# A change to a kernel

A Trainium2 kernel in raw Bass for eight cores. Each change is traced through the code before it is run; then its result is given, and at the end why.

## The inputs

From the reference program:

~~~python
D_MODEL = 1024
BATCH = 4
SEQ = 4096
DEPTH = 1
GRID_W = 64
HEAD_DIM = 64
N_NA_HEADS = D_MODEL // 128
NA_WIDTH = N_NA_HEADS * HEAD_DIM
WIN_H = 8
WIN_W = 16
N_FOURIER_GROUPS = 4
FOURIER_WIDTH = D_MODEL // 2
FOURIER_GROUP_DIM = FOURIER_WIDTH // N_FOURIER_GROUPS
IN_WIDTH = 3 * NA_WIDTH + FOURIER_WIDTH + 2 * D_MODEL
D_FF = 4 * D_MODEL
N_MOD = 6
EPS = 1e-6
def setup_inputs(seed: int = 0) -> dict:
    key = jax.random.key(seed)
    ks = jax.random.split(key, 18)
    f32 = jnp.float32
    def nrm(k, shape, fan_in):
        return jax.random.normal(k, shape, f32) * (fan_in ** -0.5)
    L = DEPTH
    return {
        "x": jax.random.normal(ks[0], (BATCH, SEQ, D_MODEL), f32),
        "c": jax.random.normal(ks[1], (BATCH, D_MODEL), f32),
        "norm1_w": 1.0 + 0.05 * jax.random.normal(ks[2], (L, D_MODEL), f32),
        "norm2_w": 1.0 + 0.05 * jax.random.normal(ks[3], (L, D_MODEL), f32),
        "w_ada": nrm(ks[4], (L, D_MODEL, N_MOD * D_MODEL), D_MODEL) * 0.5,
        "b_ada": 0.02 * jax.random.normal(ks[5], (L, N_MOD * D_MODEL), f32),
        "w_in": nrm(ks[6], (L, D_MODEL, IN_WIDTH), D_MODEL),
        "b_in": 0.02 * jax.random.normal(ks[7], (L, IN_WIDTH), f32),
        "q_norm_w": 1.0 + 0.05 * jax.random.normal(ks[8], (L, HEAD_DIM), f32),
        "k_norm_w": 1.0 + 0.05 * jax.random.normal(ks[9], (L, HEAD_DIM), f32),
        "rpb": 0.1 * jax.random.normal(ks[10], (L, N_NA_HEADS, 2 * WIN_H - 1, 2 * WIN_W - 1), f32),
        "w_na_out": nrm(ks[11], (L, NA_WIDTH, D_MODEL), NA_WIDTH),
        "w_fn_out": nrm(ks[12], (L, FOURIER_WIDTH, D_MODEL), FOURIER_WIDTH),
        "b_fn_out": 0.02 * jax.random.normal(ks[13], (L, D_MODEL), f32),
        "w_o": nrm(ks[14], (L, D_MODEL, D_MODEL), D_MODEL),
        "w_mlp_in": nrm(ks[15], (L, D_MODEL, D_FF), D_MODEL),
        "w_mlp_out": nrm(ks[16], (L, D_FF, D_MODEL), D_FF),
    }
~~~

## The kernel

This version passes the check below. Parts that the changes do not touch are left out, as marked.

~~~python
import contextlib
import numpy as np
import ml_dtypes
import concourse.bass as bass
import concourse.mybir as mybir
from concourse.bass_utils import run_bass_kernel_spmd
F32 = mybir.dt.float32
BF16 = mybir.dt.bfloat16
AF = mybir.ActivationFunctionType
ALU = mybir.AluOpType
AX = mybir.AxisListType
EPS = 1e-6
KB = 1024
# ... lines 14 to 20 stand in the diff
    qkv = [(kind, idx) for idx in range(4) for kind in "qkv"]
    fold = [x for i in range(8) for x in (qkv[i], ("w", i))] + [("b", 0)] + qkv[8:]
    last = ["q0", "k0", "v0", "q1", "k1", "v1", "q2", "k2", "m0", "q3", "k3", "v2", "K0", "K1", "V0", "K2", "K3", "m1",
            "V1", "v3"]
    groups = [["q0", "q1", "q2", "k0", "q3", "k1", "v0", "k2", "v1", "k3", "v2", "v3"],
              [kind + str(idx) for kind, idx in fold], [kind + str(idx) for kind, idx in qkv], last]
    order = [(g, name) for g, names in enumerate(groups) for name in names]
# ... lines 28 to 31 left out
    for g, pairs in enumerate([((0, 2), (4, 3)), ((0, 4), (9, 5)), ((0, 6), (4, 7)), ((0, 8), (7, 9), (13, 10))]):
        for at, q in pairs:
            i = base[g] + at
            put(i, "S", 2 * q)
            put(i + 1, "S", 2 * q + 1)
# ... lines 37 to 45 left out
    for p in range(len(order) + LAG):
        steps += inject.get(p, [])
        if p < len(order):
# ... lines 49 to 51 left out
            steps.append(("P", p, kind, idx, o, j if kind in "qk" else -1, o not in seen))
# ... lines 53 to 59 left out
def filler():
# ... lines 61 to 63 left out
    for M in range(8):
        b = 2 + 11 * M
        if M < 6:
            fill[b + 1].append(("S", 22 + 2 * M))
            fill[b + 4].append(("S", 23 + 2 * M))
            fill[b + 6].append(("L", 11 + M))
            fill[b + 7].append(("D", 11 + M))
        for t, h, at in ((0, 0, 1), (0, 1, 3), (1, 0, 7), (1, 1, 9)):
            fill[b + at].append(("V", M, t, h, 0))
            fill[b + at + 1].append(("V", M, t, h, 1))
        for t, e, at in ((0, 0, 6), (0, 1, 7), (1, 0, 11), (1, 1, 12)):
# ... lines 75 to 85 left out
def build_program():
    nc = bass.Bass("TRN2", target_bir_lowering=False)
    def din(name, shape, dt=F32):
        return nc.dram_tensor(name, list(shape), dt, kind="ExternalInput").ap()
# ... lines 90 to 96 left out
    btab_d = din("btab", [128, 8 * BT_HEAD])
# ... lines 98 to 119 left out
    PROJ = [s for s in STEPS if s[0] == "P"]
# ... lines 121 to 129 left out
    ITEMS = [(lp, h) for lp in range(16) for h in range(8)]
    FILL = filler()
    STEPS16 = [(qt, tb) for qt in range(4) for tb in range(4)]
    BEG, END, EVA, EVD = {}, {}, {}, {}
    def use_ends(key, by_act):
        END[key] = len(END) + 1
        if by_act:
            EVA[key] = len(EVA) + 1
        else:
            EVD[key] = len(EVD) + 1
    for it in range(129):
        for f in FILL[it]:
            if f[0] == "V":
                if f[4] == 0:
                    BEG[f[:4]] = len(BEG)
                else:
                    use_ends(f[:4], True)
            elif f[0] in "TXmZ":
                BEG[f] = len(BEG)
                use_ends(f, f[0] == "X" and f[3] == 1)
        if it < 128 and it % 8 == 3 and it >= 8 or it == 127:
            BEG[("att", it // 8 - 1 if it < 127 else 15)] = len(BEG)
            use_ends(("att", it // 8 - 1 if it < 127 else 15), False)
    AT = {n: key for key, n in BEG.items()}
    es = contextlib.ExitStack()
    with es:
        arena = es.enter_context(nc.sbuf_tensor("arena", [128, ARENA_BYTES // 2], BF16))
        PS_all = es.enter_context(nc.psum_tensor("ps_all", [128, 4096], F32))
        def sem(name):
            return es.enter_context(nc.semaphore(name))
        def V(off, shape, dt):
            n = int(np.prod(shape[1:]))
            esz = 2 if dt == BF16 else 4
            off = int(off)
            assert off % 4 == 0 and off + n * esz <= ARENA_BYTES, (off, shape)
            v = arena[0:shape[0], off // 2:(off + n * esz) // 2]
            if dt == F32:
                v = v.bitcast(F32)
            if len(shape) == 3:
                v = v.rearrange("p (a b) -> p a b", a=shape[1])
            elif len(shape) == 4:
                v = v.rearrange("p (a b c) -> p a b c", a=shape[1], b=shape[2])
            return v
        def bank(k):
            return PS_all[:, k * 512:(k + 1) * 512]
        def pair(k):
            return PS_all[:, k * 1024:(k + 1) * 1024]
        def bank_bf(k):
            return bank(k).bitcast(BF16)
        def bc(ap, shape):
            return ap.to_broadcast(list(shape))
# ... lines 181 to 198 left out
        brow = V(3 * KB, [128, 512], BF16)
        gate1_bc = V(4 * KB, [128, 1024], F32)
        gate2_bc = V(8 * KB, [128, 1024], F32)
        screp = V(12 * KB, [128, 8, 128], BF16)
        wada_buf = [V((14 + i * 8) * KB, [128, 8, 512], BF16) for i in range(4)]
        hT_own = V(14 * KB, [128, 8, 2048], BF16)
        qT = V(46 * KB, [128, 4, 2048], BF16)
# ... lines 206 to 212 stand in the diff
        wuT = V(171 * KB, [128, 4, 1024], BF16)
        wada2 = V(171 * KB, [128, 8, 512], BF16)
        xin = [V((179 + i * 4) * KB, [128, 1024], F32) for i in range(3)]
        junk = V(191 * KB, [128, 1024], BF16)
        kf = [V(o * KB, [128, 512], F32) for o in (193, 195)]
# ... lines 218 to 229 stand in the diff
        XC_OFF = [155 * KB, 155 * KB + 2560, 155 * KB + 5120, 187 * KB, 187 * KB + 2560]
        Xc = [V(o, [128, 2, 512], BF16) for o in XC_OFF]
        Tc = [V(o + 2048, [128, 2, 128], BF16) for o in XC_OFF]
        twb = V(205 * KB, [128, 128], BF16)
        YT = V(80 * KB, [128, 4, 2048], BF16)
        Zv = YT.rearrange("p g (b c l) -> p c (g b) l", b=4, c=64)
        WgA = [V(o * KB, [128, 8, 256], BF16) for o in (171, 175, 163, 167)]
        WgB = [V(o * KB, [128, 8, 256], BF16) for o in (143, 139, 131, 135)]
        Wna = V(147 * KB, [128, 4, 1024], BF16)
        Wfn = V(179 * KB, [128, 4, 1024], BF16)
        stga = [V(o * KB, [128, 512], F32) for o in (187, 191)]
        stgb = [V(o * KB, [128, 512], F32) for o in (189, 84)]
        mT = V(96 * KB, [128, 8, 2048], BF16)
        sa = [V((62 + i * 2) * KB, [128, 512], F32) for i in range(2)]
        sbg = [V((66 + i * 2) * KB, [128, 512], F32) for i in range(2)]
        t1 = [V((70 + i * 2) * KB, [128, 512], F32) for i in range(2)]
# ... lines 246 to 253 stand in the diff
        h2T = V(14 * KB, [128, 8, 2048], BF16)
# ... lines 255 to 261 stand in the diff
        s_win = {k: sem(f"w{k}_in") for k in "qrkvw"}
        s_ss, s_lnx = sem("x_ss"), sem("x_ln")
        s_x, s_rst, s_xs = [sem(f"x_in{i}") for i in range(3)], sem("x_rstd"), sem("xs_ready")
        s_tp, s_tpe = sem("tp_done"), sem("hT_ready")
        s_pj, s_pe_ev = sem("proj_done"), sem("proj_out")
        s_sq, s_bn, s_ln, s_rs, s_qk, s_kw = sem("qk_sq"), sem("qk_sum"), sem("qk_ln"), sem("qk_rstd"), sem("qk_normed"), sem("k_weighted")
        s_twb, s_bt, s_bte, s_wa2, s_m2 = sem("twb_in"), [sem(f"btab_in{i}") for i in range(8)], sem("btab_exp"), sem("wada2_in"), sem("mod2_ready")
        s_S, s_ex, s_P, s_PV = sem("scores"), sem("exp"), sem("probs"), sem("pv")
        s_rec, s_fin = sem("att_rec"), sem("att_norm")
        s_mu, s_mA, s_mD = sem("spare_mm"), sem("spare_act"), sem("spare_dve")
        s_x1w, s_xc, s_zB = [sem("x1_out0"), sem("x1_out1")], [sem(f"xc_in{i}") for i in range(5)], sem("z_lower")
        s_wna, s_wg, s_wf, s_wfn = sem("wna_in"), [sem(f"wg_in{i}") for i in range(4)], [sem("wf_in0"), sem("wf_in1")], sem("wfn_ready")
        s_mg, s_sa, s_sb, s_t1, s_t2, s_m = sem("mg_mm"), sem("sig_a"), sem("sig_b"), sem("mg_t1"), sem("mg_t2"), sem("mT_ready")
        s_so, s_wo = [sem("wo_in0"), sem("wo_in1")], sem("wo_ready")
        s_xr, s_C, s_acc = [sem(f"xr_in{i}") for i in range(4)], sem("wo_mm"), sem("acc_x1")
        s_xs2, s_tp2, s_h2 = sem("xs2_ready"), sem("tp2_done"), sem("h2T_ready")
        s_w1 = [sem("w1_in0"), sem("w1_in1")]
        s_st2, s_w2 = [sem("w2_in0"), sem("w2_in1")], sem("w2_ready")
# ... lines 280 to 293 stand in the diff
            def mod2(out, i):
                if i in (0, 1, 6, 7):
                    for kc in range(8):
                        ins = e.matmul(out, lhsT=screp[:, kc, :], rhs=wada2[:, kc, :], start=(kc == 0), stop=(kc == 7))
                else:
                    for cb in range(4):
# ... lines 300 to 320 left out
            for nb in range(4):
                e.wait_ge(s_wa[nb], 16)
                for cb in range(4):
                    for kc in range(8):
                        ins = e.matmul(bank(7)[:, nb * 4 + cb:nb * 4 + cb + 1],
# ... lines 326 to 328 left out
            for s in STEPS:
# ... lines 330 to 332 left out
                elif s[0] == "P":
# ... lines 334 to 336 left out
                    if p >= 6:
                        old = PROJ[p - 6]
                        if old[5] >= 0:
                            e.wait_ge(s_qk, old[5] + 1)
# ... lines 341 to 346 left out
                    out = bank(1 + p % 6)
# ... lines 348 to 368 left out
                    ins.then_inc(s_pj)
                elif s[0] == "Q":
                    j = s[1]
                    n = 512 if QK[j][4] < 4 else 256
                    e.wait_ge(s_sq, j + 1)
                    if j >= 1:
# ... lines 375 to 391 stand in the diff
                e.wait_ge(s_fin, 2 * lp + 2)
                spare_free(e, key)
                tpa = spare(key).bitcast(BF16)
                attf = att[lp % 2].rearrange("p a b -> p (a b)")
                for hp in range(4):
                    ins = e.transpose(out=tpa[:, hp * 128:(hp + 1) * 128], in_=attf[:, hp * 128:(hp + 1) * 128],
                                      identity=ident)
                ins.then_inc(s_mu)
            def fill(f):
# ... lines 401 to 411 left out
                elif f[0] == "V":
                    _, M, t, h, part = f
                    key = f[:4]
                    if part == 0:
                        if h == 1 and t == 0:
                            e.wait_ge(s_mD, EVD[("T", M, 1)])
                        spare_free(e, key)
                    for kc in range(4 * part, 4 * part + 4):
                        lhsT = hTs[M % 2][:, kc, t * 128:(t + 1) * 128] if h == 1 else hT_own[:, kc, 2 * M + t::16]
                        ins = e.matmul(spare(key), lhsT=lhsT, rhs=Wup[:, kc, :], start=(kc == 0), stop=(kc == 7))
# ... lines 422 to 433 left out
                elif f[0] == "Z":
                    k1 = f[1]
                    c, sl = k1 % 32 // 2, k1 % 2
                    rows = slice(64 if k1 == 32 else 0, 64 if k1 == 0 else 128)
# ... lines 438 to 442 left out
                    for g in range(4):
                        gs = slice(g * 128, (g + 1) * 128)
# ... lines 445 to 447 left out
                        if k1 == 0:
                            ins = e.matmul(zo, lhsT=brow[64:65, gs], rhs=twb[64:65, :], start=False, stop=True)
                    ins.then_inc(s_mu)
            e.wait_ge(s_qk, NQ)
            e.wait_ge(s_kw, NK)
            e.wait_ge(s_pe_ev, len(EVP))
# ... lines 454 to 468 stand in the diff
                    att_tp(lp - 1)
# ... lines 470 to 476 stand in the diff
            for it in range(32):
                oc, tb = it // 4, it % 4
                kb = 4 * (it % 2)
                cols = slice(tb * 512, (tb + 1) * 512)
                oA = slice(oc * 128, (oc + 1) * 128)
                oG = slice((oc % 2) * 128, (oc % 2 + 1) * 128)
                if it % 8 == 0:
                    e.wait_ge(s_wg[it // 8], 32)
                if it >= 2:
                    e.wait_ge(s_t2, it - 1)
                for kc in range(8):
                    e.matmul(bank(kb), lhsT=WgA[oc // 2][:, kc, oG], rhs=hT_own[:, kc, cols], start=(kc == 0), stop=(kc == 7))
                for kc in range(8):
                    e.matmul(bank(kb + 1), lhsT=WgB[oc // 2][:, kc, oG], rhs=hT_own[:, kc, cols], start=(kc == 0),
                             stop=(kc == 7))
                for hp in range(4):
                    e.matmul(bank(kb + 2), lhsT=Wna[:, hp, oA], rhs=attT[:, hp, cols], start=(hp == 0),
                             stop=(hp == 3))
                for gq in range(4):
                    ins = e.matmul(bank(kb + 3), lhsT=Wfn[:, gq, oA], rhs=YT[:, gq, cols], start=(gq == 0),
                                   stop=(gq == 3))
                ins.then_inc(s_mg)
            def tp2(q):
                e.wait_ge(s_xs2, 2 * q + 2)
                for half in range(2):
                    b = 2 * q + half
                    if b >= 2:
                        e.wait_ge(s_h2, b - 1)
                    for k in range(4):
                        for t in range(2):
                            kc = 4 * half + k
# ... lines 508 to 517 stand in the diff
                    hc = slice(half * 512, (half + 1) * 512)
                    for oc in range(8):
# ... lines 520 to 536 stand in the diff
                    ins.then_inc(s_u)
            def down(i):
                qt, tb = STEPS16[i]
                if tb == 0:
                    e.wait_ge(s_w2, 8 * (qt + 1))
                e.wait_ge(s_a, 8 * (i + 1))
                for tl in range(4):
                    for half in range(2):
                        n = 8 * i + 2 * tl + half
                        if n >= 4:
                            e.wait_ge(s_ac2, n - 3)
                        hc = slice(half * 512, (half + 1) * 512)
                        for fc in range(8):
# ... lines 550 to 561 stand in the diff
            def square(n):
                e.wait_ge(s_x[n % 3], 16 * (n // 3 + 1))
                e.activation(out=junk, in_=xin[n % 3], func=AF.Square, accum_out=stat[:, n:n + 1]).then_inc(s_ss)
            def rnorm(q):
                st = stat[:, 2 * q:2 * q + 2]
                e.wait_ge(s_ss, 2 * q + 2)
                e.activation(out=st, in_=st, func=AF.Ln, scale=1.0, bias=eps1k).then_inc(s_lnx)
                e.wait_ge(s_lnx, q + 1)
                e.activation(out=st, in_=st, func=AF.Exp, scale=-0.5).then_inc(s_rst)
# ... lines 571 to 579 left out
            for s in STEPS:
                if s[0] == "S":
# ... lines 582 to 585 left out
                elif s[0] == "P" and s[5] >= 0:
# ... lines 587 to 592 left out
                    e.activation(out=sq[j % 3][:, 0:n], in_=bank(1 + p % 6)[:, 0:n], func=AF.Square,
                                 bias=bin_pp[:, bcol:bcol + 1], scale=1.0).then_inc(s_sq)
                elif s[0] == "Q":
                    j = s[1]
                    n = 512 if QK[j][4] < 4 else 256
                    rs = rstd[j % 2][:, 0:n]
                    e.wait_ge(s_bn, j + 1)
                    if j >= 2:
                        e.wait_ge(s_qk, j - 1)
                    e.activation(out=rs, in_=bank(7)[:, 0:n], func=AF.Ln, scale=1.0, bias=eps64).then_inc(s_ln)
                    e.wait_ge(s_ln, j + 1)
                    e.activation(out=rs, in_=rs, func=AF.Exp, scale=-0.5).then_inc(s_rs)
# ... lines 605 to 617 stand in the diff
                    square(f[1])
                elif f[0] == "L":
                    rnorm(f[1])
                elif f[0] == "V" and f[4] == 1:
                    _, M, t, h, _ = f
                    e.wait_ge(s_mu, END[f[:4]])
                    if M >= 1:
# ... lines 625 to 632 left out
                elif f[0] == "Z":
                    k1 = f[1]
                    w = 1 if k1 in (0, 32) else 2
                    zin = spare(f).rearrange("p (b s g l) -> p b s g l", b=2, s=2, l=8)
                    e.wait_ge(s_mu, END[f])
                    if k1 == 0:
                        e.wait_ge(s_PV, 96)
# ... lines 640 to 649 stand in the diff
                fill(f)
            for it in range(32):
                oc, kb, st = it // 4, 4 * (it % 2), it % 2
                e.wait_ge(s_mg, it + 1)
                if it >= 2:
                    e.wait_ge(s_t2, it - 1)
                e.activation(out=sa[st], in_=bank(kb), func=AF.Sigmoid, bias=bin_pp[:, 16 + oc:17 + oc],
                             scale=1.0).then_inc(s_sa)
                e.activation(out=sbg[st], in_=bank(kb + 1), func=AF.Sigmoid, bias=bin_pp[:, 24 + oc:25 + oc],
                             scale=1.0).then_inc(s_sb)
            e.wait_ge(s_wo, 8)
            for g in range(16):
                st = stat[:, 40 + g:41 + g]
                e.wait_ge(s_acc, g + 1)
                e.activation(out=junk2, in_=acc[g], func=AF.Square, accum_out=st).then_inc(s_ak)
# ... lines 665 to 669 left out
                e.activation(out=st, in_=st, func=AF.Exp, scale=-0.5).then_inc(s_ak)
# ... lines 671 to 674 left out
                e.activation(out=xs2[g % 4], in_=acc[g], func=AF.Copy, scale=st).then_inc(s_xs2)
            for n in range(128):
# ... lines 677 to 679 left out
                e.activation(out=sqf[n % 2], in_=bank(n % 4), func=AF.Square).then_inc(s_sqf)
        def dve_program(e):
# ... lines 682 to 686 left out
            e.scalar_tensor_tensor(out=kw8, in0=qkw[:, 1:2], scalar=8.0, in1=qkw[:, 0:1], op0=ALU.mult, op1=ALU.mult)
            e.tensor_scalar(out=n1w32, in0=n1w, scalar1=32.0, scalar2=None, op0=ALU.mult)
            e.tensor_scalar(out=n2w32, in0=n2w, scalar1=32.0, scalar2=None, op0=ALU.mult)
# ... lines 690 to 694 left out
            def scale_x(q):
# ... lines 696 to 700 left out
                for n in (2 * q, 2 * q + 1):
                    e.tensor_scalar(out=xs[n % 4], in0=xin[n % 3], scalar1=stat[:, n:n + 1], scalar2=None,
                                    op0=ALU.mult).then_inc(s_xs)
# ... lines 704 to 706 left out
            e.tensor_tensor(out=ppx[:, 0:16], in0=bank(7)[:, 0:16], in1=bada_pp[:, 0:16], op=ALU.add).then_inc(s_vk)
            own += 1
            e.wait_ge(s_vk, own)
            e.scalar_tensor_tensor(out=gs1, in0=ppx[:, 8:16], scalar=1.0, in1=n1w32, op0=ALU.add,
                                   op1=ALU.mult).then_inc(s_m1)
# ... lines 712 to 723 left out
            for s in STEPS:
                if s[0] == "D":
                    scale_x(s[1])
                elif s[0] == "B":
# ... lines 728 to 731 left out
                    for k in range(4):
                        kc = 4 * half + k
                        tp = bank_bf(b if b < 4 else 0)
                        ins = e.tensor_scalar(out=dst[:, kc, :], in0=tp[:, k * 256:(k + 1) * 256],
                                              scalar1=gs1[:, kc:kc + 1], scalar2=sh1[:, kc:kc + 1], op0=ALU.mult,
                                              op1=ALU.add)
                    ins.then_inc(s_tpe)
                elif s[0] == "P":
# ... lines 740 to 744 left out
                    if kind == "v":
                        e.tensor_copy(out=Vaug[:, 4 * o + idx, :, 0:64],
                                      in_=bank(k).rearrange("p (a b) -> p a b", a=8)).then_inc(s_pe_ev)
                    elif kind == "w":
                        e.tensor_copy(out=Wup[:, idx, :], in_=bank(k)).then_inc(s_pe_ev)
                    elif kind == "b":
                        e.tensor_copy(out=brow[64:65, :], in_=bank(k)[64:65, :]).then_inc(s_pe_ev)
                    else:
                        mod2(bank(k), idx, s_pe_ev)
                elif s[0] == "Q":
# ... lines 755 to 758 left out
                    e.wait_ge(s_rs, j + 1)
                    if kind == "q":
                        dst = qT[:, idx, o * 512:o * 512 + n]
                    else:
                        i = KJ.index(j)
                        dst = kf[i % 2][:, 0:n]
                        if i >= 2:
# ... lines 766 to 781 stand in the diff
                e.wait_ge(s_PV, 8 * lp + 4 * half + 4)
                if lp >= 2:
                    e.wait_ge(s_fin, 2 * lp - 2)
                e.reciprocal(out=rec[lp % 2][:, hs], in_=Ops[half][:, :, 64]).then_inc(s_rec)
            def att_norm(lp, half):
                hs = slice(half * 4, half * 4 + 4)
# ... lines 788 to 790 left out
                e.tensor_tensor(out=att[lp % 2][:, hs, :], in0=Ops[half][:, :, 0:64],
                                in1=bc(rec[lp % 2][:, hs].unsqueeze(2), [128, 4, 64]), op=ALU.mult).then_inc(s_fin)
            def att_out(lp):
                key = ("att", lp)
                e.wait_ge(s_mu, END[key])
                e.tensor_tensor(out=attT[:, :, lp * 128:(lp + 1) * 128],
                                in0=spare(key).bitcast(BF16)[:, 0:512].rearrange("p (a b) -> p a b", a=4),
                                in1=bc(bin_pp[:, 8:12].unsqueeze(2), [128, 4, 128]), op=ALU.add).then_inc(s_mD)
            def fill(f):
                if f[0] == "T":
# ... lines 801 to 808 left out
                    for k in range(4):
                        kc = 4 * half + k
                        ins = e.tensor_scalar(out=hTs[M % 2][:, kc, :], in0=tp[:, k * 256:(k + 1) * 256],
                                              scalar1=gs1[:, kc:kc + 1], scalar2=sh1[:, kc:kc + 1], op0=ALU.mult,
# ... lines 813 to 829 left out
                    e.wait_ge(s_zB, ZORD.index(k1) + 1)
                    e.tensor_copy(out=zcols(k1)[0:65], in_=zin[0:65, 0, 0:w]).then_inc(s_mD)
                elif f[0] == "F":
                    r = f[1]
                    e.wait_ge(s_wf[r % 2], 32 * (r // 2 + 1))
                    e.scalar_tensor_tensor(out=Wfn[:, r // 2, (r % 2) * 512:(r % 2 + 1) * 512], in0=stgb[r % 2], scalar=svec,
# ... lines 836 to 849 stand in the diff
                    att_norm(lp - 1, 1)
                for f in FILL[it]:
                    fill(f)
                if h == 3 and lp > 0:
                    att_out(lp - 1)
            att_rec(15, 1)
# ... lines 856 to 860 left out
            e.scalar_tensor_tensor(out=gs2, in0=ppx[:, 24:32], scalar=1.0, in1=n2w32, op0=ALU.add,
                                   op1=ALU.mult).then_inc(s_m2)
            for it in range(32):
                oc, kb, st = it // 4, 4 * (it % 2), it % 2
                e.wait_ge(s_sa, it + 1)
                if it >= 2:
                    e.wait_ge(s_m, it - 1)
                e.tensor_tensor(out=t1[st], in0=bank(kb + 2), in1=sa[st], op=ALU.mult).then_inc(s_t1)
                e.wait_ge(s_sb, it + 1)
                e.scalar_tensor_tensor(out=t2[st].rearrange("p (l c) -> p l c", l=8),
                                       in0=bank(kb + 3).rearrange("p (c l) -> p l c", l=8),
                                       scalar=bfn_pp[:, oc:oc + 1], in1=sbg[st].rearrange("p (l c) -> p l c", l=8),
                                       op0=ALU.add, op1=ALU.mult).then_inc(s_t2)
            e.wait_ge(s_m2, 1)
            def h2(q):
                for half in range(2):
                    b = 2 * q + half
                    e.wait_ge(s_tp2, b + 1)
                    for k in range(4):
                        kc = 4 * half + k
                        ins = e.tensor_scalar(out=h2T[:, kc, q * 256:(q + 1) * 256],
                                              in0=bank_bf(4 + half)[:, k * 256:(k + 1) * 256],
                                              scalar1=gs2[:, kc:kc + 1], scalar2=sh2[:, kc:kc + 1], op0=ALU.mult,
                                              op1=ALU.add)
                    ins.then_inc(s_h2)
            for g in range(16):
                e.wait_ge(s_C, g + 1)
                e.wait_ge(s_xr[g % 4], 16 * (g // 4 + 1))
# ... lines 889 to 895 stand in the diff
                for fc in range(8):
                    n = 8 * i + fc
                    e.wait_ge(s_sqf, n + 1)
# ... lines 899 to 904 stand in the diff
                qt, tb = STEPS16[i]
                for tl in range(4):
                    for half in range(2):
                        n, g = 8 * i + 2 * tl + half, 4 * tb + tl
                        hc = slice(half * 512, (half + 1) * 512)
                        e.wait_ge(s_d, n + 1)
                        if qt >= 1 and tl == 0 and half == 0:
                            e.wait_ge(s_ac2, 8 * (i - 4) + 8)
                        e.tensor_tensor(out=acc[g][:, hc], in0=bank(4 + n % 4), in1=acc[g][:, hc], op=ALU.add).then_inc(s_ac2)
        def pool_program(e):
# ... lines 915 to 919 left out
            for i, kind in ((1, "k"), (2, "v")):
                for hf in range(2):
                    ks = slice(4 * hf, 4 * hf + 4)
# ... lines 923 to 925 left out
            for s in STEPS:
                if s[0] == "P":
                    p = s[1]
                    if p == 4:
                        e.wait_ge(s_pj, 4)
                        for hf in range(2):
                            gs = slice(2 * hf, 2 * hf + 2)
                            e.dma_start(out=wuT[:, gs, :], in_=wuT_v[:, gs, :]).then_inc(s_win["w"], 16)
# ... lines 934 to 940 stand in the diff
                    elif p - 1 in PM:
                        e.wait_ge(s_pj, p)
                        wada2_in(1 + PM.index(p - 1))
                elif s[0] == "Q" and s[1] in KJ:
                    j = s[1]
                    i, (_, p, _, idx, o, _, _) = KJ.index(j), QK[j]
                    n = 512 if o < 4 else 256
                    e.wait_ge(s_qk, j + 1)
                    e.tensor_scalar(out=kT[:, idx, o * 512:o * 512 + n], in0=kf[i % 2][:, 0:n], scalar1=kw8, scalar2=None,
                                    op0=ALU.mult).then_inc(s_kw)
# ... lines 951 to 969 left out
            e.wait_ge(s_PV, 128)
            e.wait_ge(s_mD, len(EVD))
            nwo = 0
            for it in range(32):
                e.wait_ge(s_t1, it + 1)
                e.wait_ge(s_t2, it + 1)
                e.tensor_tensor(out=mT[:, it // 4, (it % 4) * 512:(it % 4 + 1) * 512], in0=t1[it % 2], in1=t2[it % 2],
                                op=ALU.add).then_inc(s_m)
                if it % 3 == 2 and nwo < 8:
                    e.wait_ge(s_so[nwo % 2], 16 * (nwo // 2 + 1))
                    e.tensor_tensor(out=Wo[:, nwo, :], in0=stgo[nwo % 2], in1=gate1_bc, op=ALU.mult).then_inc(s_wo)
                    nwo += 1
            def w1(qt):
                for kc in range(8):
                    e.dma_start(out=W1q[qt % 2][:, kc, :],
                                in_=w1_v[:, kc, qt * 1024:(qt + 1) * 1024]).then_inc(s_w1[qt % 2], 16)
            def w2(qt, fc):
                i = qt * 8 + fc
                e.wait_ge(s_st2[i % 2], 16 * (i // 2 + 1))
                e.tensor_tensor(out=W2q[qt % 2][:, fc, :], in0=stg2[i % 2], in1=gate2_bc, op=ALU.mult).then_inc(s_w2)
            e.wait_ge(s_mg, 32)
# ... lines 991 to 995 left out
            for qt in range(1, 4):
                if qt >= 2:
                    e.wait_ge(s_u, 32 * (qt - 1))
                w1(qt)
                if qt >= 2:
                    e.wait_ge(s_d, 32 * (qt - 1))
                for fc in range(8):
                    w2(qt, fc)
        def sp_program(e):
# ... lines 1005 to 1025 left out
            def wfn_in(r):
                if r >= 2:
                    e.wait_ge(s_wfn, r - 1)
                cs = slice((r % 2) * 512, (r % 2 + 1) * 512)
# ... lines 1030 to 1054 left out
                cols_in(c)
            e.wait_ge(s_mu, END[("Z", ZORD[-1])])
            for i in range(8):
                if i >= 2:
                    e.wait_ge(s_wo, i - 1)
                e.dma_start(out=stgo[i % 2], in_=wo_v[:, i, :]).then_inc(s_so[i % 2], 16)
            def w2_in(i):
# ... lines 1062 to 1074 stand in the diff
                w2_in(i)
            for n in range(48, 64):
                e.wait_ge(s_ac2, 2 * n + 2)
                e.dma_start(out=out_d[(n - 48) * 128:(n - 47) * 128, :], in_=acc[n - 48]).then_inc(s_out, 16)
            e.wait_ge(s_out, 16 * 16)
        with nc.Block() as block:
            @block.tensor
# ... lines 1082 to 1098 left out
def _bias_tables(rpb, hf):
    R = _rows(hf)
    tab = np.full((128, 8, BT_HEAD), NEG, np.float32)
# ... lines 1102 to 1106 left out
    for n, (lp, m) in enumerate([(0, m) for m in range(6, 2, -1)] + [(2, m) for m in range(4, -6, -1)]):
        for a in range(2):
            e = m % 2
            krow, qrow = R[2 * lp + e + m + a], R[2 * lp + e]
            rs = min(max(qrow - 4, 0), 56)
            if not (rs <= krow <= rs + 7):
                continue
# ... lines 1114 to 1120 stand in the diff
        return _DFT_CACHE[hf]
    R = _rows(hf)
    frow = np.zeros((128, 2, 2, 2, 64))
    kp = np.arange(64)
    for i in range(128):
        for h in range(2):
# ... lines 1127 to 1130 left out
    frow = frow.reshape(128, 512)
# ... lines 1132 to 1148 left out
    tw = tw[:32].reshape(16, 2, 128, 128).transpose(0, 2, 1, 3).reshape(16, 128, 256)
    res = [t.astype(ml_dtypes.bfloat16) for t in (frow, np.ascontiguousarray(tw), twb.reshape(1, 128))]
    _DFT_CACHE[hf] = res
    return res
def _pp(v, n):
    return np.ascontiguousarray(np.asarray(v, np.float32).reshape(n, 128).T)
_NC_CACHE = {}
def make_in_maps(inputs):
# ... lines 1157 to 1169 left out
    w_fn = f("w_fn_out")[0].reshape(4, 128, 1024)
    w_in = f("w_in")[0]
    shared = {
        "w_ada": np.ascontiguousarray(f("w_ada")[0]),
        "b_ada": np.ascontiguousarray(f("b_ada")[0].reshape(1, 6144)),
        "w_in": np.ascontiguousarray(w_in),
        "wu_t": np.ascontiguousarray(w_in[:, 1536:2048].T),
        "w_na": np.ascontiguousarray(f("w_na_out")[0]),
        "wfn_a": np.ascontiguousarray(w_fn[:, ia].reshape(512, 1024)),
        "wfn_b": np.ascontiguousarray(w_fn[:, ib].reshape(512, 1024)),
        "w_o": np.ascontiguousarray(f("w_o")[0]),
        "w1": np.ascontiguousarray(f("w_mlp_in")[0]),
        "w2": np.ascontiguousarray(f("w_mlp_out")[0]),
    }
    qkw = np.stack([np.tile(f("q_norm_w")[0], 2), np.tile(f("k_norm_w")[0], 2)], axis=1)
    btabs = [_bias_tables(rpb, hf) for hf in range(2)]
    in_maps = []
    for core in range(8):
        b, hf = core // 2, core % 2
        R = _rows(hf)
        xl = np.ascontiguousarray(x[b].reshape(64, 64, 1024)[R].reshape(4096, 1024))
# ... lines 1191 to 1193 left out
        m["smalls"] = np.ascontiguousarray(np.concatenate(
            [_pp(c[b], 8), _pp(f("norm1_w")[0], 8), _pp(f("norm2_w")[0], 8), _pp(f("b_ada")[0], 48),
             _pp(f("b_in")[0], 32), _pp(f("b_fn_out")[0], 8), qkw, svec], axis=1))
        m["cst"] = np.ascontiguousarray(np.concatenate(
            [np.eye(128), bones, fc, frow.astype(np.float64)], axis=1).astype(ml_dtypes.bfloat16))
        m["btab"] = btabs[hf]
# ... lines 1200 to 1202 left out
def assemble(results, dtype=np.float32):
    out = np.empty((4, 4096, 1024), dtype)
    for core in range(8):
        b, hf = core // 2, core % 2
        R = _rows(hf)[:32]
        o = np.asarray(results[core]["out"]).reshape(32, 64, 1024)
        out[b].reshape(64, 64, 1024)[R] = o
    return out
def kernel(**inputs):
# ... lines 1212 to 1215 left out
    res = run_bass_kernel_spmd(nc, in_maps, core_ids=list(range(8)))
    return assemble(res.results)
~~~

## The check

Each version is built for the chip and then run in the instruction-level simulator with its race detector on. The run must end, and the outputs must be finite and agree with the reference within bounds. A version can fail by a data race, a semaphore race, a deadlock, NaN or inf, wrong values, a read of memory that it has not written, or a refusal by the build. The simulator fills memory that was never written with NaN and refuses most reads of bytes that still belong to an earlier tile.

## Change 1, to the kernel above

~~~diff
--- before.py
+++ after.py
@@ -14,7 +14,7 @@
 ARENA_BYTES = 206 * KB
 NEG = -30000.0
 LAG = 2
-BT_PARTS = (((0, 0, 256), (256, 384, 256)), ((0, 128, 128), (128, 384, 384)), ((0, 256, 640),))
+BT_PARTS = (((0, 1280, 256, 256), (256, 128, 256, 512)), ((0, 1408, 128, 256), (128, 128, 384, 512)))
 BT_HEAD = 896
 ZORD = [0, 32] + list(range(1, 32))
 def phase_a_steps():
@@ -206,7 +206,8 @@
         kT = V(62 * KB, [128, 4, 2304], BF16)
         hTh = V(80 * KB, [128, 8, 256], BF16)
         Vaug = V(86 * KB, [128, 18, 8, 65], BF16)
-        btab = V(105 * KB, [128, 8, BT_HEAD], BF16)
+        btab = V(105 * KB, [128, 4, 2 * BT_HEAD], BF16)
+        btab_h = V(105 * KB, [128, 8, BT_HEAD], BF16)
         Wqkv = [V((131 + i * 8) * KB, [128, 8, 512], BF16) for i in range(3)]
         xs = [V((155 + i * 2) * KB, [128, 1024], BF16) for i in range(4)]
         Wup = V(163 * KB, [128, 8, 512], BF16)
@@ -218,12 +219,11 @@
         rstd = [V((199 + i * 2) * KB, [128, 512], F32) for i in range(2)]
         sq = [V((203 + i) * KB, [128, 512], BF16) for i in range(3)]
         attT = V(46 * KB, [128, 4, 2048], BF16)
-        tmpS = [V(193 * KB + i * 1280, [128, 640], BF16) for i in range(3)]
-        Pb = [V(193 * KB + (3 + i) * 1280, [128, 640], BF16) for i in range(4)]
+        tmpS = [V(119 * KB + i * 2560, [128, 1280], BF16) for i in range(2)]
+        Pb = [V(193 * KB + i * 2560, [128, 1280], BF16) for i in range(3)]
         att = [V(202 * KB + i * KB, [128, 8, 64], BF16) for i in range(2)]
         rec = [V(204 * KB + i * 32, [128, 8], F32) for i in range(2)]
-        Ops = [bank(4)[:, 0:260].rearrange("p (a b) -> p a b", a=4),
-               bank(5)[:, 0:260].rearrange("p (a b) -> p a b", a=4)]
+        Ops = [bank(b)[:, 0:260].rearrange("p (a b) -> p a b", a=4) for b in (3, 4)]
         hTs = [V((131 + i * 4) * KB, [128, 8, 256], BF16) for i in range(2)]
         Vb = [V((80 + i) * KB, [128, 512], BF16) for i in range(4)]
         X1b = [V((139 + i * 2) * KB, [128, 2, 512], BF16) for i in range(2)]
@@ -246,8 +246,8 @@
         t2 = [V((74 + i * 2) * KB, [128, 512], F32) for i in range(2)]
         stgo = [V((155 + i * 4) * KB, [128, 1024], F32) for i in range(2)]
         Wo = V(187 * KB, [128, 8, 1024], BF16)
-        acc = [V((131 + 4 * g if g < 8 else 62 + 4 * (g - 8) if g < 12 else 80 + 4 * (g - 12)) * KB, [128, 1024], F32)
-               for g in range(16)]
+        acc = [V(o * KB, [128, 1024], F32)
+               for o in [155, 159] + list(range(131, 155, 4)) + list(range(62, 78, 4)) + list(range(80, 96, 4))]
         W1q = [V(46 * KB, [128, 8, 1024], BF16), V(96 * KB, [128, 8, 1024], BF16)]
         W2q = [V(163 * KB, [128, 8, 1024], BF16), V(112 * KB, [128, 8, 1024], BF16)]
         stg2 = [V((179 + i * 4) * KB, [128, 1024], F32) for i in range(2)]
@@ -255,7 +255,7 @@
         xs2 = [V(o * KB, [128, 1024], BF16) for o in (128, 78, 203, 6)]
         junk2 = V(4 * KB, [128, 1024], BF16)
         aTq = [V((187 + i * 8) * KB, [128, 8, 512], BF16) for i in range(2)]
-        sqf = [V(o * KB, [128, 512], F32) for o in (128, 203)]
+        sqf = [V(o * KB, [128, 512], F32) for o in (128, 78)]
         s_cst, s_sm, s_gbc = sem("cst_in"), sem("smalls_in"), sem("gbc_in")
         s_wa, s_sc, s_rep = [sem(f"wada_in{i}") for i in range(4)], sem("silu"), sem("silu_rep")
         s_mod, s_m1, s_vk, s_ak = sem("mod1_mm"), sem("mod1_ready"), sem("dve_own"), sem("act_own")
@@ -280,14 +280,16 @@
         s_u, s_sqf, s_a, s_d, s_ac2, s_out = sem("up_mm"), sem("up_sq"), sem("up_act"), sem("down_mm"), sem("acc_add"), sem("out_done")
         def spare_free(e, key):
             n = BEG[key]
-            if n >= 2:
-                old = AT[n - 2]
+            if n >= 3:
+                old = AT[n - 3]
                 if old in EVA:
                     e.wait_ge(s_mA, EVA[old])
                 else:
                     e.wait_ge(s_mD, EVD[old])
         def spare(key):
-            return bank(6 + BEG[key] % 2)
+            return bank(5 + BEG[key] % 3)
+        def pos(t, jj):
+            return 512 * t + 128 * jj if jj < 4 else 1024 + 128 * t
         def zcols(k1):
             return Zv[:, k1:k1 + 1] if k1 in (0, 32) else Zv[:, k1:65 - k1:64 - 2 * k1]
         def pe_program(e):
@@ -375,17 +377,19 @@
                         e.wait_ge(s_ln, j)
                     e.matmul(bank(7)[:, 0:n], lhsT=bones, rhs=sq[j % 3][:, 0:n], start=True,
                              stop=True).then_inc(s_bn)
-            def scores(it):
-                lp, h = ITEMS[it]
-                c1, hp = max(lp + 2, 3), h // 2
-                if it >= 2:
-                    e.wait_ge(s_ex, it)
-                for jj in range(4 if lp < 2 else 5):
+            def scores(i):
+                lp, h = ITEMS[2 * i]
+                c1, hp, nt = max(lp + 2, 3), h // 2, 4 if lp < 2 else 5
+                if i >= 1:
+                    e.wait_ge(s_ex, i)
+                for u in range(nt + 1):
                     for t in range(2):
-                        pr = slice(64 * t, 64 * t + 64)
-                        ins = e.matmul(pair(t)[:, jj * 128:(jj + 1) * 128],
-                                       lhsT=kT[pr, hp, (c1 - jj) * 128:(c1 - jj + 1) * 128],
-                                       rhs=qT[pr, hp, lp * 128:(lp + 1) * 128], start=True, stop=True)
+                        jj = u - t
+                        if 0 <= jj < nt:
+                            pr = slice(64 * t, 64 * t + 64)
+                            ins = e.matmul(PS_all[:, pos(t, jj):pos(t, jj) + 128],
+                                           lhsT=kT[pr, hp, (c1 - jj) * 128:(c1 - jj + 1) * 128],
+                                           rhs=qT[pr, hp, lp * 128:(lp + 1) * 128], start=True, stop=True)
                 ins.then_inc(s_S)
             def att_tp(lp):
                 key = ("att", lp)
@@ -454,15 +458,15 @@
             scores(0)
             for it, (lp, h) in enumerate(ITEMS):
                 if it % 2 == 0 and it + 2 < 128:
-                    scores(it + 2)
+                    scores(it // 2 + 1)
                 for f in FILL[it]:
                     fill(f)
-                e.wait_ge(s_P, it + 1)
+                e.wait_ge(s_P, it // 2 + 1)
                 if h % 4 == 0 and lp >= 1:
                     e.wait_ge(s_fin, 2 * (lp - 1) + h // 4 + 1)
                 c1, nt = max(lp + 2, 3), 4 if lp < 2 else 5
                 for jj in range(nt):
-                    ins = e.matmul(Ops[h // 4][:, h % 4, :], lhsT=Pb[it % 4][:, jj * 128:(jj + 1) * 128],
+                    ins = e.matmul(Ops[h // 4][:, h % 4, :], lhsT=Pb[it // 2 % 3][:, pos(it % 2, jj):pos(it % 2, jj) + 128],
                                    rhs=Vaug[:, c1 - jj, h, :], start=(jj == 0), stop=(jj == nt - 1))
                 ins.then_inc(s_PV)
                 if h == 3 and lp > 0:
@@ -470,7 +474,7 @@
             att_tp(15)
             for f in FILL[128]:
                 fill(f)
-            e.wait_ge(s_ex, 128)
+            e.wait_ge(s_ex, 64)
             e.wait_ge(s_wna, 16)
             e.wait_ge(s_wfn, 8)
             e.wait_ge(s_mD, len(EVD))
@@ -508,10 +512,11 @@
                             ins = e.transpose(out=bank_bf(4 + half)[:, k * 256 + t * 128:k * 256 + (t + 1) * 128],
                                               in_=xs2[(2 * q + t) % 4][:, kc * 128:(kc + 1) * 128], identity=ident)
                     ins.then_inc(s_tp2)
-            e.wait_ge(s_t2, 32)
-            e.wait_ge(s_m, 32)
+            e.wait_ge(s_t2, 31)
             e.wait_ge(s_wo, 8)
             for g in range(16):
+                if g % 4 == 0:
+                    e.wait_ge(s_m, 29 + g // 4)
                 if g >= 2:
                     e.wait_ge(s_acc, g - 1)
                 for half in range(2):
@@ -520,17 +525,22 @@
                         ins = e.matmul(pair(g % 2)[:, hc], lhsT=mT[:, oc, g * 128:(g + 1) * 128], rhs=Wo[:, oc, hc],
                                        start=(oc == 0), stop=(oc == 7))
                 ins.then_inc(s_C)
+                if g == 3:
+                    e.wait_ge(s_t2, 32)
                 if g >= 3 and g % 2 == 1:
                     tp2((g - 3) // 2)
-            tp2(7)
             def up(i):
                 qt, tb = STEPS16[i]
                 if tb == 0:
                     e.wait_ge(s_w1[qt % 2], 128 * (qt // 2 + 1))
+                if qt == 0:
+                    e.wait_ge(s_h2, 4 * tb + 4)
                 for fc in range(8):
                     n = 8 * i + fc
                     if n >= 4:
                         e.wait_ge(s_a, n - 3)
+                    else:
+                        e.wait_ge(s_acc, 15 + n // 2)
                     for kc in range(8):
                         ins = e.matmul(bank(n % 4), lhsT=W1q[qt % 2][:, kc, fc * 128:(fc + 1) * 128],
                                        rhs=h2T[:, kc, tb * 512:(tb + 1) * 512], start=(kc == 0), stop=(kc == 7))
@@ -550,12 +560,13 @@
                             ins = e.matmul(bank(4 + n % 4), lhsT=aTq[i % 2][:, fc, tl * 128:(tl + 1) * 128],
                                            rhs=W2q[qt % 2][:, fc, hc], start=(fc == 0), stop=(fc == 7))
                         ins.then_inc(s_d)
-            e.wait_ge(s_acc, 16)
-            e.wait_ge(s_h2, 16)
             up(0)
+            tp2(7)
             for i in range(16):
                 if i + 1 < 16:
                     up(i + 1)
+                if i == 0:
+                    e.wait_ge(s_h2, 16)
                 down(i)
         def act_program(e):
             own = 0
@@ -605,13 +616,13 @@
                 elif s[0] == "E":
                     h = s[1]
                     e.wait_ge(s_bt[h], 16)
-                    e.activation(out=btab[:, h, :], in_=btab[:, h, :], func=AF.Exp).then_inc(s_bte)
-            def exp(it):
-                nk = 512 if it < 16 else 640
-                e.wait_ge(s_S, it // 2 + 1)
-                if it >= 3:
-                    e.wait_ge(s_P, it - 2)
-                e.activation(out=tmpS[it % 3][:, 0:nk], in_=pair(it % 2)[:, 0:nk], func=AF.Exp).then_inc(s_ex)
+                    e.activation(out=btab_h[:, h, :], in_=btab_h[:, h, :], func=AF.Exp).then_inc(s_bte)
+            def exp(i):
+                nk = 1024 if i < 8 else 1280
+                e.wait_ge(s_S, i + 1)
+                if i >= 2:
+                    e.wait_ge(s_P, i - 1)
+                e.activation(out=tmpS[i % 2][:, 0:nk], in_=PS_all[:, 0:nk], func=AF.Exp).then_inc(s_ex)
             def fill(f):
                 if f[0] == "S":
                     e.wait_ge(s_ss, f[1])
@@ -640,10 +651,9 @@
                     e.activation(out=zcols(k1)[64:128], in_=zin[64:128, 1, 0:w], func=AF.Copy).then_inc(s_zB)
             e.wait_ge(s_qk, NQ)
             exp(0)
-            exp(1)
             for it in range(128):
-                if it + 2 < 128:
-                    exp(it + 2)
+                if it % 2 == 0 and it + 2 < 128:
+                    exp(it // 2 + 1)
                 for f in FILL[it]:
                     fill(f)
             for f in FILL[128]:
@@ -766,16 +776,22 @@
                             e.wait_ge(s_kw, i - 1)
                     e.scalar_tensor_tensor(out=dst, in0=bank(1 + p % 6)[:, 0:n], scalar=bin_pp[:, bcol:bcol + 1],
                                            in1=rstd[j % 2][:, 0:n], op0=ALU.add, op1=ALU.mult).then_inc(s_qk)
-            def probs(it):
-                lp, h = ITEMS[it]
-                e.wait_ge(s_ex, it + 1)
-                if it < 8:
-                    e.wait_ge(s_bte, h + 1)
-                if it >= 4:
-                    e.wait_ge(s_PV, it - 3)
-                for a, b, nk in BT_PARTS[min(lp, 2)]:
-                    ins = e.tensor_tensor(out=Pb[it % 4][:, a:a + nk], in0=tmpS[it % 3][:, a:a + nk],
-                                          in1=btab[:, h, b:b + nk], op=ALU.mult)
+            def probs(i):
+                lp, h = ITEMS[2 * i]
+                S, P, tab = tmpS[i % 2], Pb[i % 3], btab[:, h // 2]
+                e.wait_ge(s_ex, i + 1)
+                if i < 4:
+                    e.wait_ge(s_bte, h + 2)
+                if i >= 3:
+                    e.wait_ge(s_PV, 2 * i - 4)
+                if lp >= 2:
+                    ins = e.tensor_tensor(out=P, in0=S, in1=tab[:, 0:1280], op=ALU.mult)
+                else:
+                    S2, P2 = [a[:, 0:1024].rearrange("p (t n) -> p t n", t=2) for a in (S, P)]
+                    for a, b, n, step in BT_PARTS[lp]:
+                        T2 = tab[:, b - b % step:b - b % step + 2 * step].rearrange("p (t n) -> p t n", t=2)
+                        ins = e.tensor_tensor(out=P2[:, :, a:a + n], in0=S2[:, :, a:a + n],
+                                              in1=T2[:, :, b % step:b % step + n], op=ALU.mult)
                 ins.then_inc(s_P)
             def att_rec(lp, half):
                 hs = slice(half * 4, half * 4 + 4)
@@ -836,14 +852,13 @@
                                            in1=stga[r % 2], op0=ALU.mult, op1=ALU.add).then_inc(s_wfn)
             e.wait_ge(s_qk, NQ)
             probs(0)
-            probs(1)
             for it, (lp, h) in enumerate(ITEMS):
                 if h == 4:
                     att_rec(lp, 0)
                 if h == 0 and lp >= 1:
                     att_rec(lp - 1, 1)
-                if it + 2 < 128:
-                    probs(it + 2)
+                if h % 2 == 0 and it + 2 < 128:
+                    probs(it // 2 + 1)
                 if h == 4:
                     att_norm(lp, 0)
                 if h == 0 and lp >= 1:
@@ -889,7 +904,6 @@
                 e.tensor_tensor(out=acc[g], in0=pair(g % 2), in1=acc[g], op=ALU.add).then_inc(s_acc)
                 if g >= 3 and g % 2 == 1:
                     h2((g - 3) // 2)
-            h2(7)
             def relu2(i):
                 if i >= 2:
                     e.wait_ge(s_d, 8 * (i - 1))
@@ -899,6 +913,7 @@
                     e.scalar_tensor_tensor(out=aTq[i % 2][:, fc, :], in0=bank(n % 4), scalar=0.0, in1=sqf[n % 2],
                                            op0=ALU.is_gt, op1=ALU.mult).then_inc(s_a)
             relu2(0)
+            h2(7)
             for i in range(16):
                 if i + 1 < 16:
                     relu2(i + 1)
@@ -934,7 +949,7 @@
                     elif p in (16, 20):
                         e.wait_ge(s_pj, p)
                         for h in range(p - 16, p - 12):
-                            e.dma_start(out=btab[:, h, :], in_=btab_d[:, h * BT_HEAD:(h + 1) * BT_HEAD]).then_inc(s_bt[h], 16)
+                            e.dma_start(out=btab_h[:, h, :], in_=btab_d[:, h * BT_HEAD:(h + 1) * BT_HEAD]).then_inc(s_bt[h], 16)
                     elif p == PWB + 2:
                         e.wait_ge(s_pj, PWB + 1)
                         wada2_in(0)
@@ -1062,13 +1077,15 @@
                 if i >= 2:
                     e.wait_ge(s_w2, i - 1)
                 e.dma_start(out=stg2[i % 2], in_=w2_v[:, i, :]).then_inc(s_st2[i % 2], 16)
-            e.wait_ge(s_mg, 32)
-            e.wait_ge(s_m, 32)
             e.wait_ge(s_wo, 8)
             for g in range(16):
+                if g == 8:
+                    e.wait_ge(s_m, 32)
                 if g >= 4:
                     e.wait_ge(s_acc, g - 3)
                 e.dma_start(out=acc[g], in_=x_d[g * 128:(g + 1) * 128, :]).then_inc(s_xr[g % 4], 16)
+                if g == 1:
+                    e.wait_ge(s_mg, 32)
                 if g % 2 == 1:
                     w2_in(g // 2)
             for i in range(8, 32):
@@ -1114,7 +1131,9 @@
             vals = rpb[:, krow - qrow + 7, :][:, cidx]
             blk = np.where(colok[None], vals, NEG).astype(np.float32)
             tab[a * 64:(a + 1) * 64, :, n * 64:(n + 1) * 64] = blk.transpose(1, 0, 2)
-    return np.ascontiguousarray(tab.reshape(128, 8 * BT_HEAD))
+    tab = tab.reshape(128, 4, 2, BT_HEAD)
+    return np.ascontiguousarray(np.concatenate(
+        [tab[..., a:b].reshape(128, 4, 2 * (b - a)) for a, b in ((256, 768), (768, 896), (0, 256))], axis=2).reshape(128, 8 * BT_HEAD))
 _DFT_CACHE = {}
 def _dft_tables(hf):
     if hf in _DFT_CACHE:
~~~

### Trace

1. The hunks in order.
 - BT_PARTS: new (a, b, n, step) tuples for lp 0 and 1.
 - btab becomes [128,4,1792], with btab_h as a per-chunk alias at 105 KB.
 - tmpS: 2 × 2560 B at 119 KB. Pb: 3 × 2560 B at 193 KB. Ops: banks 3 and 4.
 - acc: new offsets, acc[0] and acc[1] at 155 and 159 KB. sqf: 128 and 78 KB.
 - spare: ring of 3 on banks 5 to 7. pos() is new.
 - scores, exp, probs: one call per head pair. s_ex, s_P now count pairs, as s_S does.
 - PE merge tail: s_t2 31, staged s_m, s_t2 32 at g == 3, up(0) before tp2(7), staged s_h2 and s_acc.
 - DVE: h2(7) after relu2(0). Pool: btab DMA through btab_h. SP: waits redistributed. Host: table regrouped.

2. Score layout. pos(0,0..3) is 0..511 (bank 0), pos(1,0..3) is 512..1023 (bank 1), pos(0,4) is 1024 and pos(1,4) is 1152 (bank 2). No matmul crosses a bank. Ops take 3 and 4, spares 5 to 7, so nothing in phase B overlaps. With nt=4 the loop u=0..4 yields 8 matmuls and the last is (t=1, jj=3). With nt=5 it yields 10 and the last is (1,4).

3. Can the two row tiles collide in bank 2? The Trainium skill's PSUM page says different row tiles may not write one bank × quadrant at the same time. Issue order at the end is (0,4), (1,3), (1,4). Tile t=1 must stream (1,3), 128 columns into bank 1, before (1,4), while (0,4) starts just ahead of (1,3) with equal length. So (0,4) has ended its column stream when (1,4) begins. The stagger `jj = u - t` separates them, though by timing and not by a wait.

4. Attention semaphores.
 - `scores(i)` waits s_ex ≥ i: exp(i-1) has drained the single score area.
 - exp(i) for i≥2 waits s_P ≥ i-1: probs(i-2) released tmpS[i%2].
 - probs(i) for i≥3 waits s_PV ≥ 2i-4. Pb[i%3] was last used by pair i-3, items 2i-6 and 2i-5, whose count is 2i-4. Exact.
 - PV at item `it` waits s_P ≥ it//2+1, exact, and `ins.then_inc(s_P)` fires once per pair, after the last part.
 - First trip: scores(0), exp(0), probs(0); at it=0 scores(1) needs s_ex 1. At it=64, scores(33) needs s_ex 33, from exp(32), issued by ACT at it=62. At it=126 no more scores. Final count is 64, matching `e.wait_ge(s_ex, 64)`.

5. Deadlock among PE, ACT and DVE? At h=4, it=8lp+4, att_rec waits s_PV 8lp+4, meaning items through it-1. Those need probs(it/2-1), issued at it-2. PE's h=4 wait s_fin ≥ 2lp needs att_norm(lp-1,1), issued by DVE at it=8lp. probs at position it needs s_PV it-2. Every wait points backwards.

6. Table contents. Host order per pair: 256:768 of both heads (0..1023), 768:896 of both (1024..1279), 0:256 of both (1280..1791).
 - lp≥2: P[0:512] meets 256..767 and P[1024:1152] meets 768..895, equal to the old (0,256,640).
 - lp=0: (0,1280,256,256) gives 0..255; (256,128,256,512) gives offset 128 in 256.., that is 384..639. Both match the old.
 - lp=1: (0,1408,128,256): 1408%256=128, base 1280, gives 128..255. (128,128,384,512) gives 384..767. Match.
 The exp on btab_h is elementwise over the same bytes, 8 × 896. Pair hp spans chunks 2hp and 2hp+1, and `s_bte, h + 2` covers both.

7. Moved buffers in phase B. btab ends at 105+14 = 119 KB, so tmpS takes 119..124 KB. Printed views there are mT and W2q[1] only. mT is written by Pool after s_PV 128, beyond the last probs. Lines 181 to 198 may hold other views and are not shown. Pb at 193..200.5 KB overlays kf and rstd[0]. probs(0) waits s_qk NQ and s_ex 1, and exp(0) follows scores, which follow `e.wait_ge(s_kw, NK)`. kf readers are done.

8. Spare ring. Tile n and n-3 share a bank and spare_free waits for n-3's evacuation. The wait is looser than before, so it adds no cycle. First uses of 5, 6, 7 follow s_qk NQ and s_pe_ev. Could some X read have leaned on the old two-slot wait? Lines 422 to 433 are left out; nothing printed shows it. Before the merge, s_mD len(EVD) is awaited, and the DVE half of each Z waits s_zB, so the final ACT copies are covered as well.

9. Merge into the output projection. s_t2 ≥ 31 ends it=30's readers of banks 0..3; DVE waited s_sb first, so ACT's reads are over. it=31 uses 4..7, and tp2(0) on bank 4 follows s_t2 32. mT columns of g come from it=28+g//4, whose s_m count is 29+g//4: g=0 needs 29, g=12 needs 32. Exact. No cycle: Pool reaches s_wo 8 by it=23.

10. acc loads. acc[0..1] at 155..163 KB replace stgo, gated by s_wo 8. After g=1, s_mg 32 gates w2_in(0) (Wfn at 179) and acc[2..7] (WgB 131..147, Wna 147..155). acc[8..11] at 62..78 overlay sa, sbg, t1, t2, gated by s_m 32 at g == 8. acc[12..15] overlay YT, read by the finished mg. s_xr[g%4] gets its next DMA only after s_acc g-3, so no partial count is shared.

11. Tail order on PE: tp2(6) at g=15, up(0), tp2(7), up(1), s_h2 16, down(0).
 - up(0): banks 0,1 need s_acc 15 (g=14), banks 2,3 need 16. s_h2 ≥ 4 covers q=0,1, the 512 columns read; tb=3 needs 16.
 - up(0) needs s_a up to 4 from relu2(0), which DVE runs before h2(7).
 - tp2(7) needs s_h2 13 and 14; h2(6), run at g=15, supplies both. h2(7) then gets s_tp2 16 before PE needs more s_a. No cycle.
 - down(0) writes banks 4..7 after s_h2 16, so h2(7)'s reads of 4,5 are over.

12. Does sqf clobber xs2 still needed by tp2(7)? tp2(7) reads xs2[14%4] and xs2[15%4], at 203 and 6 KB. sqf is at 128 and 78, xs2[0] and xs2[1], last read by tp2(6), which PE completes before up(0)'s s_u. 78..80 lies past acc[11]'s end at 78. The old 203 would have clashed; the move avoids it. aTq over Wo (187..203) is written after up(0), hence after the last g.

13. Weighing: no fault is found on the printed lines. The riskiest new access is ACT's exp over banks 0..2 against the next pair's scores, closed by `e.wait_ge(s_ex, i)`; next is bank 2's two row tiles, separated by the stagger. The remaining doubt is an unseen view in 119..124 KB or an unseen dependence on the old ring. The version is expected to pass.

Verdict before the run: it passes the check (chance of passing: 81 in 100).

### Result

The version failed with a data race.

~~~text
PsumBankConflict: PSUM bank conflict (core 0): PE WRITE(ps_all) and the earlier PE WRITE(ps_all) both use PSUM bank 2, partitions 0-31, and nothing orders them: the earlier instruction is PE instruction #1026 and engine PE is only synchronized with PE instructions through #1000. PSUM collision: two Tensor Engine matmuls from different row tiles (stationary operands at SBUF partitions 0 and 64, tiling mode 64x128) write the same PSUM bank quadrant (partitions 0-127 and 0-127) without ordering. The PE array runs different row tiles of one tiling mode concurrently; on trn2 this is NRT error 1004 (PSUM_COLLISION) at 4 or more fp32 columns per matmul and silently wrong sums at 1-2 columns.
Prior Instruction I-1298 :  PE Matmult out=[dt.float32@ps_all_set+1024:[[4096, 128], [1, 128]]] in=[dt.bfloat16@arena_set+23808:[[105472, 64], [1, 128]], dt.bfloat16@arena_set+31744:[[105472, 64], [1, 128]]] start_tensor_calc=True stop_tensor_calc=True tile_size=(64, 128) tile_position=(0, 0) 
Current Instruction I-1300 :  PE Matmult out=[dt.float32@ps_all_set+1152:[[4096, 128], [1, 128]]] in=[dt.bfloat16@arena_set+6774016:[[105472, 64], [1, 128]], dt.bfloat16@arena_set+6781952:[[105472, 64], [1, 128]]] start_tensor_calc=True stop_tensor_calc=True tile_size=(64, 128) tile_position=(64, 0)  update:S[scores]++1
~~~

## Trying a fix

Step 3 met this fault and set it aside as timing: (0,4) at column 1024 and (1,4) at column 1152 are row tiles (0, 0) and (64, 0), both in bank 2, instructions I-1298 and I-1300. A repair must make the second wait for the first's completion; no bank is free to separate them.

~~~diff
--- before.py
+++ after.py
@@ -268,4 +268,5 @@
         s_twb, s_bt, s_bte, s_wa2, s_m2 = sem("twb_in"), [sem(f"btab_in{i}") for i in range(8)], sem("btab_exp"), sem("wada2_in"), sem("mod2_ready")
         s_S, s_ex, s_P, s_PV = sem("scores"), sem("exp"), sem("probs"), sem("pv")
+        s_row = sem("score_row0")
         s_rec, s_fin = sem("att_rec"), sem("att_norm")
         s_mu, s_mA, s_mD = sem("spare_mm"), sem("spare_act"), sem("spare_dve")
@@ -388,7 +389,11 @@
                         if 0 <= jj < nt:
                             pr = slice(64 * t, 64 * t + 64)
+                            if jj == 4 and t == 1:
+                                e.wait_ge(s_row, i - 7)
                             ins = e.matmul(PS_all[:, pos(t, jj):pos(t, jj) + 128],
                                            lhsT=kT[pr, hp, (c1 - jj) * 128:(c1 - jj + 1) * 128],
                                            rhs=qT[pr, hp, lp * 128:(lp + 1) * 128], start=True, stop=True)
+                            if jj == 4 and t == 0:
+                                ins.then_inc(s_row)
                 ins.then_inc(s_S)
             def att_tp(lp):
~~~

Five blocks start at lp 2, pair 8, so (0,4) raises `s_row` to i - 7 and (1,4) waits for exactly that. The increment precedes its wait on PE, so no deadlock arises. Across pairs `s_ex` already orders bank 2, and banks 0 and 1 each keep one row tile. One more semaphore is used. The remaining risk is a second fault behind this early stop: left-out lines, the ring of three, or the merged tail. These weigh little. Chance of passing: 84 in 100.

The patched version passed the check.

The pass confirms that this wait was all the check asked for; the patched version was not run on a chip. The patch cures the fault: `s_row` counts the completion of (0,4) before (1,4) may write. It gives up the overlap of those two matmuls and holds the rest of PE's program behind (1,4) until (0,4) completes; the layout, the pair calls and (1,3) between them stay. A wait was not the only repair, as the try's "must" says: a spare ring of two, as before the change, would leave a bank to part the two blocks, with the layout and `exp` changed to suit. No other printed place needs mending. The ring of three and the merged tail passed together, and no run tested either alone.

## Why change 1 failed

The deciding rule is the Trainium skill's PSUM page: different row tiles may not write one bank × quadrant at once, and software must synchronize them. Queue order does not do so. Before the change `pair(t)` gave each row tile two banks of its own, 0 and 1 or 2 and 3, so no wait was needed. The page reports error 1004 for overlapping writes of this kind at four or more columns. Whether the one-matmul stagger would let these two overlap on a chip is not run.

The trace in hindsight. Step 3 went wrong. It found the exact pair and quoted the rule, then closed with "The stagger `jj = u - t` separates them, though by timing and not by a wait". It took (1,4)'s place in the queue behind (1,3), together with the equal stream lengths of (0,4) and (1,3), as an order between (0,4) and (1,4). The printed `scores` showed no semaphore between the two. Stream end is also not the last PSUM write: the TensorE page gives about 128 cycles of drain after the last column enters. Step 13 then repeated that the stagger separates the two and found no fault. The patched version puts a wait where step 3 relied on timing.

Step 5 has a harmless slip: DVE issues `probs(it // 2 + 1)` at position `it`, so `probs(it/2-1)` is issued at it-4, not at it-2; the wait still points backwards.

Step 12 has another: aTq[0] is not written after `up(0)` but while it runs, since its later blocks wait on `s_a`. The conclusion stands, because PE issues `up(0)` after the last output-projection matmul and matmuls complete in program order, so the reads of `Wo` are over at the first `s_u`.

Step 9's "Exact" holds; step 4's counts hold too: i for `s_ex`, 2i-4 for `s_PV`, 64 at the end.

To carry over. When a change packs outputs of matmuls from different row tiles of one tiling mode (here operands that start at partitions 0 and 64, mode 64x128) into one PSUM bank and quadrant, look for a wait, directly on the earlier write or through another engine, or an explicit drain that orders the earlier write before the later one; an intervening matmul on the same queue is not an order.
